# A change to a kernel

A Trainium2 kernel in Tile. Each change is traced through the code before it is run; then its result is given, and at the end why.

## The inputs

From the reference program:

~~~python
D_MODEL = 1024
BATCH = 1
SEQ = 2048
DEPTH = 1
N_Q_HEADS = 8
N_KV_HEADS = 2
HEAD_DIM = 64
WINDOW = 128
ATTN_BLOCK = WINDOW
ROPE_THETA = 10000.0
MLSTM_HEADS = 4
MLSTM_HEAD_DIM = 128
MLSTM_CHUNK = 64
CONV_WIDTH = 4
D_FF = -(-8 * D_MODEL // (3 * 256)) * 256
NORM_EPS = 1e-6
ATTN_Q_WIDTH = N_Q_HEADS * HEAD_DIM
ATTN_KV_WIDTH = N_KV_HEADS * HEAD_DIM
MLSTM_WIDTH = MLSTM_HEADS * MLSTM_HEAD_DIM
IN_SPLIT_SIZES = (ATTN_Q_WIDTH, ATTN_KV_WIDTH, ATTN_KV_WIDTH,
                  MLSTM_WIDTH, MLSTM_WIDTH, MLSTM_WIDTH, MLSTM_WIDTH,
                  MLSTM_HEADS, MLSTM_HEADS, D_MODEL, D_MODEL)
IN_WIDTH = sum(IN_SPLIT_SIZES)
kernel_name = 'hybrid_swa_sink_mlstm_gated_block'
~~~

The reference program's inputs, by name, type and shape:

~~~text
x: float32 [1, 2048, 1024]
c: float32 [1, 1024]
positions: int32 [1, 2048]
w_ada: float32 [1, 1024, 6144]
b_ada: float32 [1, 6144]
g_pre_mix: float32 [1, 1024]
g_post_mix: float32 [1, 1024]
w_in: float32 [1, 1024, 4872]
b_if: float32 [1, 8]
conv_w: float32 [1, 4, 1024]
conv_b: float32 [1, 1024]
attn_sinks: float32 [1, 8]
mlstm_norm_w: float32 [1, 512]
w_branch_attn: float32 [1, 512, 1024]
w_branch_mlstm: float32 [1, 512, 1024]
w_out: float32 [1, 1024, 1024]
g_pre_ffn: float32 [1, 1024]
g_post_ffn: float32 [1, 1024]
w_ffn_gate: float32 [1, 1024, 2816]
w_ffn_up: float32 [1, 1024, 2816]
w_ffn_down: float32 [1, 2816, 1024]
~~~

## The kernel

This version passes the check below. Parts that the changes do not touch are left out, as marked.

~~~python
import math
from contextlib import ExitStack
import numpy as np
import concourse.bass as bass
import concourse.tile as tile
from concourse import mybir
from concourse.masks import make_identity
F32 = mybir.dt.float32
F32R = mybir.dt.float32r
I32 = mybir.dt.int32
U32 = mybir.dt.uint32
AF = mybir.ActivationFunctionType
ALU = mybir.AluOpType
AX = mybir.AxisListType
PSUM = bass.MemoryType.PSUM
P = 128
S = 2048
D = 1024
KD = D // P
TB = 512
NT = TB // P
NBLK = S // TB
FF = 2816
NFF = FF // P
T2 = 1024
NP = NFF // 2
HQ, HKV, HD = 8, 2, 64
GQ = HQ // HKV
MH, MD = 4, 128
EPS = 1e-6
NEG = -1.0e30
L_X, L_HT = 16000.0, 1400.0
L_ROPE, L_ROPEK, L_QK, L_ATT2 = 5000.0, 2100.0, 1500.0, 3500.0
L_GATE, L_SCAN = 1800.0, 3000.0
L_SOFT, L_PT, L_PV = 8000.0, 1300.0, 1000.0
L_ML, L_KW, L_OUT, L_STATE = 3200.0, 2600.0, 1500.0, 1500.0
L_S, L_LN = 1800.0, 5000.0
ADA = [(0, 256, (0,)), (256, 256, ()), (512, 256, ()), (768, 256, ())]
ADA_AHEAD = (1, 3, 4)
C_Q, C_K, C_QM, C_KM, C_VM, C_OM, C_IF, C_GA, C_GM = 0, 512, 768, 1280, 1792, 2304, 2816, 2824, 3848
PI = math.pi
def _parts(value, bits):
    out, rest = [], value
    for b in bits:
        if b is None:
            out.append(float(np.float32(rest)))
            break
        e = math.floor(math.log2(abs(rest))) if rest else 0
        q = 2.0 ** (e - b + 1)
        part = math.floor(rest / q) * q
        out.append(part)
        rest -= part
    return out
def decoder_block(ctx: ExitStack, tc: tile.TileContext, a: dict, out: bass.AP, dbg=None):
    nc = tc.nc
    V, A, G, T = nc.vector, nc.scalar, nc.gpsimd, nc.tensor
# ... lines 57 to 59 left out
    const = ctx.enter_context(tc.tile_pool(name="const", bufs=1))
    const.tile([P, 8], F32, name="const_end")
    small = ctx.enter_context(tc.tile_pool(name="small", bufs=2))
    small.tile([P, 8], F32, name="small_end", bufs=1)
    wpool = ctx.enter_context(tc.tile_pool(name="wpool", bufs=2))
    hpool = ctx.enter_context(tc.tile_pool(name="hpool", bufs=1))
    bpool = ctx.enter_context(tc.tile_pool(name="bpool", bufs=9))
    ps_acc = ctx.enter_context(tc.tile_pool(name="ps_acc", bufs=4, space=PSUM))
    ps_mix = ctx.enter_context(tc.tile_pool(name="ps_mix", bufs=4, space=PSUM))
    mpool = p1.enter_context(tc.tile_pool(name="mpool", bufs=1))
    tpool = p1.enter_context(tc.tile_pool(name="tpool", bufs=1))
    opool = ctx.enter_context(tc.tile_pool(name="opool", bufs=1, side="right"))
    kvp = p1k.enter_context(tc.tile_pool(name="kvp", bufs=1, side="right"))
    uid = [0]
    def nm(s):
        uid[0] += 1
        return f"{s}{uid[0]}"
    def acc_tile():
        return ps_acc.tile([P, 512], F32, tag="acc", name=nm("acc"))
    def mix_tile():
        return ps_mix.tile([P, 512], F32, tag="mix", name=nm("mix"))
    def tx(shape, dtype=F32):
        return tpool.tile(shape, dtype, tag="tx", name=nm("tx"), bufs=6)
    def tm(shape, dtype=F32):
        return mpool.tile(shape, dtype, tag="tm", name=nm("tm"), bufs=9)
    def big(shape, dtype=F32):
        t = bpool.tile([P, 2048], dtype, tag="big", name=nm("big"))
        return t.rearrange("p (k c) -> p k c", k=shape[0])
    w_ada = a["w_ada"][0]
    def load_x(src, big, i):
        xb = big([2, D])
        nc.sync.dma_start(xb, src[i * 256:(i + 1) * 256, :].rearrange("(t p) c -> p t c", p=P))
        return xb
    def load_ada(c0, n):
        kn = 2048 // n
        raws = {0: [], 1: []}
        for k0 in range(0, KD, 4):
            for part in (0, 1):
                if k0 % kn == 0:
                    raws[part].append(big([kn, n]))
                nc.sync.dma_start(raws[part][-1][:, k0 % kn:k0 % kn + 4, :],
                                  w_ada[:, part * D + c0:part * D + c0 + n].rearrange("(p k) c -> p k c", k=KD)[:, k0:k0 + 4, :])
        return {part: [raws[part][k // kn][:, k % kn, :] for k in range(KD)] for part in (0, 1)}
# ... lines 103 to 119 left out
    c_sb = const.tile([P, KD], F32, name="c_sb")
    nc.sync.dma_start(c_sb, a["c"].rearrange("o (p k) -> (o p) k", k=KD))
    b_if = const.tile([P, 8], F32, name="b_if")
    nc.sync.dma_start(b_if, a["b_if"].to_broadcast([P, 8]))
    sinks = const.tile([P, HQ], F32, name="sinks")
    nc.sync.dma_start(sinks, a["attn_sinks"].to_broadcast([P, HQ]))
    ada_raws = {c0: load_ada(c0, n) for c0, n, _ in ADA[:ADA_AHEAD[0]]}
    ident = const.tile([P, P], F32, name="ident")
    make_identity(nc, ident)
    ones = const.tile([P, P], F32, name="ones")
    V.memset(ones, 1.0)
    m_prev = const.tile([P, P], F32, name="m_prev")
    G.affine_select(out=m_prev, in_=ones, pattern=[[1, P]], compare_op=ALU.is_gt, fill=0.0, base=0, channel_multiplier=-1)
    mt_cur = const.tile([P, P], F32, name="mt_cur")
    G.affine_select(out=mt_cur, in_=ones, pattern=[[1, P]], compare_op=ALU.is_ge, fill=0.0, base=0, channel_multiplier=-1)
    mt_prev = const.tile([P, P], F32, name="mt_prev")
    V.tensor_scalar(mt_prev, mt_cur, -1.0, 1.0, op0=ALU.mult, op1=ALU.add)
    cneg = const.tile([P, P], F32, name="cneg")
    V.tensor_scalar(cneg, mt_prev, NEG, None, op0=ALU.mult)
    negc = const.tile([P, P], F32, name="negc")
    G.memset(negc, NEG)
    nhalf = const.tile([P, 4], F32, name="nhalf")
    G.memset(nhalf, -0.5)
    half_pi = const.tile([P, 1], F32, name="half_pi")
    G.memset(half_pi, PI / 2)
    inv_freq = const.tile([P, HD // 2], F32, name="inv_freq")
# ... lines 146 to 148 left out
    cols = const.tile([P, P], F32, name="cols")
# ... lines 150 to 152 left out
    def col(name, i=0, n=1):
        return cols[:, off[name] + i:off[name] + i + n]
# ... lines 155 to 158 left out
    pos = const.tile([P, S // P], F32, name="pos")
    V.tensor_copy(pos, psp[:, :S // P])
    now = [0.0]
    streams = []
    def mm(o, lhsT, rhs, start, stop, resumed=False):
        n = int(np.prod(rhs.shape[1:]))
        now[0] += max(110.0, n * 0.422) if rhs.dtype == F32R else max(218.0, n * 1.7)
        return T.matmul(o, lhsT=lhsT, rhs=rhs, start=start, stop=stop, skip_group_check=resumed)
    def transpose(o, i):
        now[0] += 110.0
        k = i.shape[0]
        T.transpose(o, i, ident[:k, :k])
    def spawn(gen, delay=0.0):
        st = [now[0] + delay, gen, False, False]
        streams.append(st)
        return st
    def step(st):
        try:
            r = next(st[1])
            r, st[3] = r if isinstance(r, tuple) else (r, False)
            st[0] = now[0] + r
        except StopIteration:
            st[2] = True
            streams.remove(st)
    def tick(banks=True):
        while True:
            due = [st for st in streams if st[0] <= now[0] and (banks or not st[3])]
            if not due:
                return
            step(min(due, key=lambda st: st[0]))
    def finish(sts):
        for st in sts:
            while not st[2]:
                now[0] = max(now[0], min(q[0] for q in streams))
                tick()
    RAWC = KD * 264
    def raw_tile(shape):
        n = int(np.prod(shape))
        t = wpool.tile([P, RAWC], F32, tag="raw", name=nm("raw"))
        return t[:, :n].rearrange("p (k c) -> p k c", k=shape[0])
    def split_tile(name):
        return wpool.tile([P, 1024], F32R, tag="split", name=nm(name), bufs=4)
    def split(src, shape, pair_heads=False, eng=V):
        n = int(np.prod(shape))
        hi, lo = split_tile("whi"), split_tile("wlo")
# ... lines 204 to 216 left out
        def __init__(self, load):
            self.load, self.tile, self.left = load, None, 0
    class Piece:
        def __init__(self, raw, view, shape, mms, pair_heads=False):
            self.raw, self.view, self.shape, self.mms, self.pair_heads = raw, view, shape, mms, pair_heads
            self.wt = None
            raw.left += 1
    def mm3(ps, l, r, first, last):
        mm(ps, l[0], r[0], first, False)
        mm(ps, l[0], r[1], False, False)
        mm(ps, l[1], r[0], False, last)
    def raw_cols(w, nk, c0, n):
        def load():
            t = raw_tile([nk, n])
            nc.sync.dma_start(t, w[:, c0:c0 + n].rearrange("(k p) c -> p k c", p=P))
            return t
        return Raw(load)
    def raw_rows(w, k0, nk, c0):
        def load():
            t = raw_tile([nk, 512])
            nc.sync.dma_start(t, w[k0 * P:(k0 + nk) * P, c0:c0 + 512].rearrange("(k p) c -> p k c", p=P))
            return t
        return Raw(load)
    def feature_tile(raw, view, k, i, rhs, evac):
        def mms(wt):
            ps = acc_tile()
            for kk in range(k):
                mm3(ps, (wt[0][:, kk, :], wt[1][:, kk, :]), rhs(kk), kk == 0, kk == k - 1)
                yield
            evac(i, ps)
        return Piece(raw, view, [k, P], mms)
    def feature_tiles(w, k, c0, n, rhs, evac):
        for i0 in range(0, n, 2):
            raw = raw_cols(w, k, c0 + i0 * P, 2 * P)
            for j in range(2):
                yield feature_tile(raw, lambda t, j=j: t[:, :, j * P:(j + 1) * P], k, i0 + j, rhs, evac)
    def token_group(srcs, nk, n, lhs, evac, pair_heads=False, stagger=1):
        acc = []
        srcs = list(srcs)
        held = []
        def make(si, k0, kc):
            def mms(wt):
                if not acc:
                    acc.extend(acc_tile() for _ in range(NT))
                held.append((wt, k0, kc))
                if len(srcs) - stagger <= si < len(srcs) - 1:
                    return
                for t in range(NT):
                    for w_, k0_, kc_ in held:
                        for j in range(kc_):
                            kk = k0_ + j
                            mm3(acc[t][:, :n], lhs(kk, t), (w_[0][:, j, :], w_[1][:, j, :]), kk == 0, kk == nk - 1)
                            yield
                    if si == len(srcs) - 1:
                        evac(t, acc[t])
                held.clear()
            return mms
        for si, (raw, view, k0, kc) in enumerate(srcs):
            yield Piece(raw, view, [kc, n], make(si, k0, kc), pair_heads)
    def srcs_rows(w, nk, c0):
        for k0 in range(0, nk, 4):
            kn = min(4, nk - k0)
            raw = raw_rows(w, k0, kn, c0)
            for j in range(0, kn, 2):
                yield raw, (lambda t, j=j: t[:, j:j + 2, :]), k0 + j, 2
# ... lines 282 to 284 left out
        raws = []
# ... lines 286 to 288 left out
        nload = nsplit = 0
# ... lines 290 to 316 left out
    s1 = const.tile([P, KD], F32, name="s1")
    s2 = const.tile([P, KD], F32, name="s2")
    b1 = const.tile([P, 48], F32, name="b1")
    V.tensor_scalar(b1, cols[:, off["b_ada"]:off["b_ada"] + 48], 1.0, None, op0=ALU.add)
    sh1 = const.tile([P, KD], F32, name="sh1")
    sh2 = const.tile([P, KD], F32, name="sh2")
    gg_m = mpool.tile([P, D], F32, name="gg_m")
# ... lines 324 to 349 left out
    def ada_terms(acc, raw, k0, kn):
        for k in range(kn):
            c_ = c_sb[:, k0 + k:k0 + k + 1]
            if k0 + k == 0:
                V.tensor_scalar(acc, raw[:, k, :], c_, None, op0=ALU.mult)
            else:
                V.scalar_tensor_tensor(acc, raw[:, k, :], c_, acc, op0=ALU.mult, op1=ALU.add)
    def ada_first(c0, n, raws, on_pe):
        t0, nt = c0 // P, n // P
        acc = [tm([P, n]) for _ in range(2)]
        pt = mix_tile()
# ... lines 361 to 376 left out
    def ada_stream(parts, gap):
        for part, kind in parts:
            for ch in range(4):
                c0 = part * D + ch * 256
                acc = small.tile([P, 256], F32, tag="acc_ada", name=nm("acc_ada"), bufs=1)
# ... lines 382 to 393 left out
    def rsqrt_of_sumsq(ss, n, r=None):
        ms = small.tile([P, 4], F32, tag="ms", name=nm("ms"), bufs=4)
        V.tensor_scalar(ms[:, :n], ss, 1.0 / D, EPS, op0=ALU.mult, op1=ALU.add)
        if r is None:
            r = small.tile([P, 4], F32, tag="rs", name=nm("rs"), bufs=6)
        G.tensor_tensor(r[:, :n], ms[:, :n], nhalf[:, :n], op=ALU.pow)
        return r
    WHOLE = mybir.DependencyInfo(mybir.DependencyClass.Sync, mybir.DependencyReason.DATA)
    H = {}
    def hprep(key, src, big, s_c, sh_c, first=False):
        hi = hpool.tile([P, KD, TB], F32R, tag="hhi", name=nm("hhi"))
        lo = hpool.tile([P, KD, TB], F32R, tag="hlo", name=nm("hlo"))
# ... lines 406 to 408 left out
        for i in range(2):
            xb = xbs[i]
            ss = small.tile([P, 4], F32, tag="ss", name=nm("ss"), bufs=4)
# ... lines 412 to 433 left out
    rx = const.tile([P, S // P], F32, name="rx")
    def residual_out(nk, lhs, w, keep, resid, gg, dst, t0, late=None):
        st = {}
        def evac(hf, t, ps):
            if not st:
                st["ss"] = small.tile([P, 8], F32, tag="ss8", name=nm("ss8"), bufs=2)
# ... lines 440 to 455 left out
        def norm_and_add(t, y):
            ss = st["ss"]
            s = small.tile([P, 1], F32, tag="ss1", name=nm("ss1"), bufs=4)
            V.tensor_tensor(s, ss[:, t:t + 1], ss[:, 4 + t:5 + t], op=ALU.add)
            r = rsqrt_of_sumsq(s, 1)
            sx = small.tile([P, 2], F32, tag="sx", name=nm("sx"), bufs=4)
# ... lines 462 to 478 left out
    def load_rows(src):
        def rows(t, c):
            xr = unit() if "pool" in F else tx([P, 512])
            nc.sync.dma_start(xr, src[t * P:(t + 1) * P, c])
            return xr
        return rows
    x1 = [tc.dram_tile([TB, D], F32, name=f"x1_{b}") for b in range(NBLK)]
    def rope_tables(b):
        def t_():
            return tx([P, NT, 32])
# ... lines 489 to 491 left out
        MAG = 1.5 * 2.0 ** 23
        def rnd(dst, src, step, scale=None):
            if scale is None:
                V.tensor_scalar(dst, src, MAG * step, None, op0=ALU.add)
            else:
                V.tensor_scalar(dst, src, scale, MAG * step, op0=ALU.mult, op1=ALU.add)
            V.tensor_scalar(dst, dst, -MAG * step, None, op0=ALU.add)
        first = True
        for e in (20, 8):
            rnd(t1, y, 2.0 ** e)
# ... lines 502 to 515 left out
            V.scalar_tensor_tensor(fr, t1, fc * sc, fr, op0=ALU.mult, op1=ALU.add)
            first = False
        rnd(t1, fr, 1.0)
        V.tensor_tensor(fr, fr, t1, op=ALU.subtract)
        p1, p2, p3 = _parts(2.0 * PI, (12, 12, None))
        def reduce_(z):
            rnd(t1, z, 1.0, scale=1.0 / (2.0 * PI))
            for p_ in (p1, p2, p3):
                V.scalar_tensor_tensor(z, t1, -p_, z, op0=ALU.mult, op1=ALU.add)
# ... lines 525 to 530 left out
        sin = small.tile([P, NT, 32], F32, tag="sin", name=nm("sin"), bufs=1)
        cos = small.tile([P, NT, 32], F32, tag="cos", name=nm("cos"), bufs=1)
# ... lines 533 to 535 left out
    kth = kvp.tile([P, P + TB], F32R, name="kth")
    ktl = kvp.tile([P, P + TB], F32R, name="ktl")
    vat = kvp.tile([P, NT + 1, P], F32, name="vat")
    vmt = kvp.tile([P, NT, MH, MD + 1], F32, name="vmt")
    for t in range(NT):
        V.memset(vmt[:, t, :, MD:MD + 1], 1.0)
    hist = kvp.tile([P, 8, 3], F32, name="hist")
    V.memset(hist, 0.0)
    gt = kvp.tile([P, NT, 36], F32, name="gt")
    V.memset(gt, 0.0)
    rw = kvp.tile([68, TB], F32, name="rw")
    V.memset(rw, 0.0)
    mrow = kvp.tile([MH, TB + 1], F32, name="mrow")
    V.memset(mrow, 0.0)
    kvp.tile([P, 48], F32, name="kvp_end")
    C = {}
    def c_tile(n):
        C[n] = kvp.tile([P, MH, MD + 1], F32, tag="cst", name=nm("cst"), bufs=3)
        return C[n]
    hp0 = hprep(0, x_d[0:TB, :], big, s1, sh1, first=True)
    next(hp0)
    tables = {}
    def first_h(c0, n, on_pe):
        ada_first(c0, n, ada_raws[c0], on_pe)
        for _ in range(n // P):
            next(hp0)
    w_ba = a["w_branch_attn"][0]
    w_bm = a["w_branch_mlstm"][0]
    def block(b):
        R = {}
        def lhs_h(kk, t):
            return tuple(p_[:, kk, t * P:(t + 1) * P] for p_ in H[b])
        def rhs_h(kk):
            return tuple(p_[:, kk, :] for p_ in H[b])
        def big_of(key, dtype=F32):
            if key not in R:
                R[key] = big([4, TB], dtype)
            return R[key]
        def rope(ps, heads, t):
            sin, cos = tables[b]
            W = heads * HD
# ... lines 577 to 591 left out
        def q_stream(t, y):
            yield L_ROPE
            qth, qtl = big_of("qth", F32R), big_of("qtl", F32R)
            pt = mix_tile()
            for j in range(GQ):
                transpose(pt[:, j * P:(j + 1) * P], y[:, j * P:(j + 1) * P])
            pv = pt.rearrange("p (j t) -> p j t", j=GQ)
            hi = qth[:, :, t * P:(t + 1) * P]
            A.activation(hi, pv, AF.Copy, scale=HD ** -0.5)
            V.scalar_tensor_tensor(qtl[:, :, t * P:(t + 1) * P], pv, HD ** -0.5, hi.bitcast(F32), op0=ALU.mult, op1=ALU.subtract)
        R["qk"] = []
        def evac_q(t, ps):
            R["qk"].append(spawn(q_stream(t, rope(ps, HQ, t))))
        yield from token_group(srcs_rows(w_in, KD, C_Q), KD, 512, lhs_h, evac_q, pair_heads=True)
        def carry():
            if b > 0:
                V.tensor_copy(kth[:, :P], kth[:, TB:TB + P].bitcast(F32))
                V.tensor_copy(ktl[:, :P], ktl[:, TB:TB + P].bitcast(F32))
                V.tensor_copy(vat[:, 0, :], vat[:, NT, :])
        yield carry
        if b == 2:
            yield lambda: F.update(hc=spawn(h_combine(0, STAGED, 8500.0)))
        def load_kv():
            raw = raw_tile([KD, 264])
            nc.sync.dma_start(raw[:, :, :256], w_in[:, C_K:C_K + 256].rearrange("(k p) c -> p k c", p=P))
            nc.sync.dma_start(raw[:, :, 256:], w_in[:, C_IF:C_IF + 8].rearrange("(k p) c -> p k c", p=P))
            return raw
        def k_stream(t, y):
            yield L_ROPEK
            pt = mix_tile()
            transpose(pt[:, :P], y)
            hi = kth[:, (t + 1) * P:(t + 2) * P]
            A.copy(hi, pt[:, :P])
            V.tensor_tensor(ktl[:, (t + 1) * P:(t + 2) * P], pt[:, :P], hi.bitcast(F32), op=ALU.subtract)
        def evac_kv(t, ps):
            V.tensor_tensor(gt[:, t, 0:4], ps[:, 256:260], b_if[:, 0:4], op=ALU.add)
            V.tensor_tensor(gt[:, t, 32:36], ps[:, 260:264], b_if[:, 4:8], op=ALU.add)
            A.copy(vat[:, t + 1, :], ps[:, 128:256])
            R["qk"].append(spawn(k_stream(t, rope(ps, HKV, t))))
        raw_kv = Raw(load_kv)
        yield from token_group([(raw_kv, (lambda r, j=j: r[:, j:j + 2, :]), j, 2) for j in range(0, KD, 2)], KD, 264, lhs_h, evac_kv)
        def gates():
            fv = gt[:, :, 32:36]
            e_, u_, d_, l_, n_ = [small.tile([P, NT, 4], F32, tag=f"sp{i}", name=nm("sp"), bufs=1) for i in range(5)]
# ... lines 636 to 663 left out
            sm = small.tile([MH, 8], F32, tag="sm", name=nm("sm"), bufs=1)
# ... lines 665 to 670 left out
            mp = small.tile([P, MH, 8], F32, tag="mp", name=nm("mp"), bufs=1)
# ... lines 672 to 676 left out
            cl = small.tile([P, NT, 3, 4], F32, tag="cl", name=nm("cl"), bufs=1)
# ... lines 678 to 680 left out
            ex = small.tile([P, 3, NT, MH], F32, tag="ex", name=nm("ex"), bufs=1)
# ... lines 682 to 687 left out
        def attention(t):
            qth, qtl = R["qth"], R["qtl"]
            yah, yal = big_of("yah", F32R), big_of("yal", F32R)
            first = b == 0 and t == 0
            qs = slice(t * P, (t + 1) * P)
            k0 = P if first else 0
            ks = slice(t * P + k0, t * P + 2 * P)
            mx = small.tile([P, HQ], F32, tag="mx", name=nm("mx"))
            nm_ = small.tile([P, HQ], F32, tag="nmx", name=nm("nmx"))
            sums = small.tile([P, HQ], F32, tag="sums", name=nm("sums"))
            es = small.tile([P, HQ], F32, tag="es", name=nm("es"))
            banks = {}
            sc = {g: tm([P, GQ, P]) for g in range(2)}
            for jj in range(2):
                for g in range(2):
                    banks[g, jj] = mix_tile()
                for u in range(2):
                    j = 2 * jj + u
                    for lt, rt, st_, sp_ in ((qth, kth, True, False), (qth, ktl, False, False), (qtl, kth, False, True)):
                        for g in range(2):
                            pr = slice(g * 64, (g + 1) * 64)
# ... lines 709 to 734 left out
            for g in range(2):
                pt = mix_tile()
                for j in range(GQ):
                    transpose(pt[:, j * P:(j + 1) * P], sc[g][:, j, :])
                pc = tm([P, GQ, P])
                ptv = pt.rearrange("p (j q) -> p j q", j=GQ)
                masked = V.tensor_tensor(pc, ptv, mt_cur.unsqueeze(1).to_broadcast([P, GQ, P]), op=ALU.mult)
                pcs.append(pc)
                if not first:
                    pp = tm([P, GQ, P])
                    masked = V.tensor_tensor(pp, ptv, mt_prev.unsqueeze(1).to_broadcast([P, GQ, P]), op=ALU.mult)
# ... lines 746 to 748 left out
            for src_, tt, st_, sp_ in ((pcs, t + 1, True, first), (pps, t, False, True)):
                for g, p_ in enumerate(src_):
                    ins = mm(yps[g * 64:(g + 1) * 64, :], vat[:, tt, g * 64:(g + 1) * 64], p_.rearrange("p j q -> p (j q)"), st_, sp_)
                    if st_ and g == 0:
                        tc.add_manual_dep(ins.ins, masked.ins.name, WHOLE, reason="both heads' products together")
# ... lines 754 to 757 left out
        def attention_pair(ts):
            for t in ts:
                yield from attention(t)
                yield 500.0
        def stage2():
            finish(R["qk"])
            R["att"] = [spawn(attention_pair((0, 2)), L_QK), spawn(attention_pair((1, 3)), L_QK + L_ATT2)]
            R["gs"] = [spawn(gates(), L_QK)]
            if b == 0:
                R["ada_m"] = [spawn(ada_stream([(2, "gate")], 5000.0))]
        yield stage2
        def evac_v(t, ps):
            A.copy(vmt[:, t, :, :MD], ps.rearrange("p (h d) -> p h d", h=MH))
        yield from token_group(srcs_rows(w_in, KD, C_VM), KD, 512, lhs_h, evac_v)
        def evac_ga(i, ps):
            A.copy(big_of(("ga", i // 4))[:, i % 4, :], ps)
        yield from feature_tiles(w_in, KD, C_GA, KD, rhs_h, evac_ga)
        def evac_qk(i, ps):
# ... lines 776 to 786 left out
            V.scalar_tensor_tensor(dst, ac, 1.0 if i < 4 else MD ** -0.5, sg, op0=ALU.mult, op1=ALU.mult)
        yield lambda: finish(R["att"] + R["gs"])
        yield from feature_tiles(w_in, KD, C_QM, 8, rhs_h, evac_qk)
        def evac_o(i, ps):
            om = big_of("om")[:, i, :]
            A.activation(om, ps, AF.Sigmoid)
            V.tensor_scalar(om, om, col("norm_w", i), None, op0=ALU.mult)
        yield from feature_tiles(w_in, KD, C_OM, 4, rhs_h, evac_o)
        def chunk_state(c):
# ... lines 796 to 820 left out
            for hh in range(MH):
                mm(pcn[hh // 2][:, (hh % 2) * 129:(hh % 2) * 129 + 129], kw[:, hh, :], vmt[:, c, hh, :], True, True)
            for hh in range(MH):
                o = pcn[hh // 2][:, (hh % 2) * 129:(hh % 2) * 129 + 129]
# ... lines 825 to 828 left out
        def chunk_out(c):
# ... lines 830 to 836 left out
            for hh in range(MH):
                mm(pS[:, hh * P:(hh + 1) * P], km[:, hh, cs], qm[:, hh, cs], True, True)
            V.tensor_tensor(wd, pS.rearrange("p (h t) -> p h t", h=MH), wd, op=ALU.mult)
            yield L_S
            den = small.tile([P, MH], F32, tag="den", name=nm("den"))
            st = small.tile([P, MH, 6], F32, tag="st", name=nm("st"))
            mv = small.tile([P, MH, 2], F32, tag="mv", name=nm("mv"))
            vr = small.tile([P, MH], F32, tag="vr", name=nm("vr"))
            pn = [mix_tile() for _ in range(2)]
            for hh in range(MH):
                o = pn[hh // 2][:, (hh % 2) * 129:(hh % 2) * 129 + 129]
                if n_ > 0:
                    mm(o, qs_[:, hh, :], C[n_][:, hh, :], True, False)
                mm(o, wd[:, hh, :], vmt[:, c, hh, :], n_ == 0, True)
            for hh in range(MH):
                V.bn_stats(st[:, hh, :], pn[hh // 2][:, (hh % 2) * 129:(hh % 2) * 129 + P])
# ... lines 853 to 862 left out
            cf = small.tile([P, MH], F32, tag="cf", name=nm("cf"))
# ... lines 864 to 877 left out
        def mlstm():
            outs = []
            for c in range(NT):
                yield from chunk_state(c)
                outs.append(spawn(chunk_out(c), L_OUT))
                yield L_STATE
            R["outs"] = outs
        def stage4():
            for i in range(2):
                A.activation(R["ga", i], R["ga", i], AF.Sigmoid)
            R["ml"] = [spawn(mlstm(), L_ML)]
        yield stage4
        def branch_tiles(w, perm, rhs, evac):
            for i0 in range(0, KD, 4):
                def load(i0=i0):
                    raw = raw_tile([4, 512])
                    if perm:
                        for g in range(2):
                            nc.sync.dma_start(raw[g * 64:(g + 1) * 64],
                                              w[g * 256:(g + 1) * 256, i0 * P:i0 * P + 512].rearrange("(j d) c -> d j c", d=64))
                    else:
                        nc.sync.dma_start(raw, w[:, i0 * P:i0 * P + 512].rearrange("(k p) c -> p k c", p=P))
                    return raw
                raw = Raw(load)
                for i2 in range(0, 4, 2):
                    def mms(wt, i=i0 + i2):
                        hi, lo = rhs()
                        for j in range(2):
                            ps = acc_tile()
                            for kk in range(4):
                                mm3(ps, tuple(p_[:, kk, j * P:(j + 1) * P] for p_ in wt), (hi[:, kk, :], lo[:, kk, :]), kk == 0, kk == 3)
                                yield
                            evac(i + j, ps)
                    yield Piece(raw, (lambda t, i2=i2: t[:, :, i2 * P:(i2 + 2) * P]), [4, 256], mms)
        def evac_a(i, ps):
            g_ = R["ga", i // 4][:, i % 4, :]
            V.tensor_tensor(g_, ps, g_, op=ALU.mult)
        yield from branch_tiles(w_ba, True, lambda: (R["yah"], R["yal"]), evac_a)
        def evac_gm(i, ps):
            A.copy(big_of(("gm", i // 4))[:, i % 4, :], ps)
        yield from feature_tiles(w_in, KD, C_GM, KD, rhs_h, evac_gm)
        def stage5():
            finish(R["ml"])
            finish(R["outs"])
            if b + 1 == NBLK:
                finish(R_ada[1:])
                finish([F["hc"]])
                open_hc()
                for n_, i_ in (("11", 0), ("11", 1), ("21", 0), ("21", 1), ("T2", 0), ("T2", 1), ("T4", 0)):
                    fetch(n_, i_)
            for i in range(2):
                A.activation(R["gm", i], R["gm", i], AF.Sigmoid)
        yield stage5
        def evac_m(i, ps):
            g_ = R["gm", i // 4][:, i % 4, :]
            hi, lo = big_of(("mh", i // 4), F32R)[:, i % 4, :], big_of(("ml", i // 4), F32R)[:, i % 4, :]
            V.tensor_tensor(g_, ps, g_, op=ALU.mult)
            V.tensor_tensor(g_, g_, R["ga", i // 4][:, i % 4, :], op=ALU.add)
            A.copy(hi, g_)
            G.tensor_tensor(lo, g_, hi.bitcast(F32), op=ALU.subtract)
        yield from branch_tiles(w_bm, False, lambda: (R["ymh"], R["yml"]), evac_m)
        def stage6():
            if b == 0:
                finish(R["ada_m"])
                R_ada.append(spawn(ada_stream([(4, "scale"), (3, "shift")], 9000.0)))
            if b == 1:
                finish(R_ada)
                R_ada.append(spawn(ada_stream([(5, "gate")], 12000.0)))
            if b + 1 < NBLK:
                R["hp"] = spawn(hprep(b + 1, x_d[(b + 1) * TB:(b + 2) * TB, :], big, s1, sh1))
                tables[b + 1] = rope_tables(b + 1)
        yield stage6
        if b + 1 == NBLK:
            yield lambda: [fetch(n_, i_) for n_, i_ in (("T4", 1), ("T1", 0), ("T1", 1))]
        last = list(residual_out(KD, lambda kk, t: tuple(R[m, kk // 4][:, kk % 4, t * P:(t + 1) * P] for m in ("mh", "ml")),
                                 a["w_out"][0], big, load_rows(x_d[b * TB:(b + 1) * TB, :]), gg_m, x1[b], b * NT,
                                 F["rest"] if b + 1 == NBLK else None))
        yield from last[:-1]
        if b + 1 == NBLK:
            yield lambda: F["ahead"](2)
        yield last[-1]
        if b + 1 < NBLK:
            yield lambda: finish([R["hp"]])
    R_ada = []
    PROD = (("11", "11"), ("12", "21"), ("S2", "T2"), ("22", "T4"), ("S1", "T1"), ("S3", "T3"), ("S4", "22"))
    IN_X = (0, 2, 4, 6)
    wg, wu, wdn = a["w_ffn_gate"][0], a["w_ffn_up"][0], a["w_ffn_down"][0]
    NB2 = S // T2
    HC = {}
    F = {"rest": [], "loads": 0, "deep": False}
    as_d = [tc.dram_tile([P, 7, NP, TB], F32, name=f"as_d{i}") for i in range(NB2)]
    ws_d = tc.dram_tile([P, 4, NP, TB], F32, name="ws_d")
    def unit():
        return F["pool"].tile([P, TB], F32, tag="w", name=nm("w"), bufs=16)
    def quad(t):
        return t.rearrange("p (k c) -> p k c", k=4)
    def split_unit(src, hi=None, lo=None):
        if hi is None:
            t = split_tile("hl")
            hi, lo = t[:, :TB], t[:, TB:]
        v = (lambda t: quad(t)) if len(src.shape) == 3 else (lambda t: t)
        A.copy(v(hi), src)
        V.tensor_tensor(v(lo), src, v(hi).bitcast(F32), op=ALU.subtract)
        return hi, lo
    class Part:
        def __init__(self, raw, prep, mms, weave=False):
            self.raw, self.prep, self.mms, self.weave = raw, prep, mms, weave
            self.before = lambda: None
            raw.left += 1
    def run2(items):
        items = list(items)
        parts = [p for p in items if isinstance(p, Part)]
        raws = []
        for p in parts:
            if p.raw not in raws:
                raws.append(p.raw)
        nload = nprep = done = 0
        made = {}
        def advance(most=len(parts)):
            nonlocal nload, nprep
            while True:
                alive = sum(1 for r in raws[max(0, nload - 5):nload] if r.left)
                if nload < len(raws) and alive < (4 if F["deep"] else 2):
                    raws[nload].tile = raws[nload].load()
                    nload += 1
                    continue
                if nprep < most and nprep < done + parts[nprep].ahead and parts[nprep].raw.tile is not None:
                    p = parts[nprep]
                    made[nprep] = p.prep()
                    p.raw.left -= 1
                    nprep += 1
                    continue
                return
        yield advance
        for it in items:
            if not isinstance(it, Part):
                it()
                continue
            advance()
            it.before()
            for _ in it.mms(made.pop(done)):
                tick(it.weave)
            done += 1
            advance()
    NAMES = ("11", "21", "T2", "T4", "T1", "T3", "22")
    def open_hc():
        p1k.close()
        hcp = ctx.enter_context(tc.tile_pool(name="hcp", bufs=1, side="right", reuse_waits="tile"))
        for name, tag in (("11", "hhi"), ("21", "hlo")):
            t = hpool.tile([P, KD, TB], F32R, tag=tag, name=f"hc{name}")
            HC[name] = t[:, :4, :], t[:, 4:, :]
        t2h, t2l, t4h = [hcp.tile([P, 4, TB], F32R, name=f"hc{x}") for x in ("T2h", "T2l", "T4h")]
        hcp.tile([P, 8], F32, name="hc_end")
        HC["T2"] = t2h, t2l
        HC["T4"] = [t4h, None]
        HC["T1"], HC["T3"], HC["22"] = [None, None], [None, None], [None, None]
    def hc_part(name, i):
        if HC[name][i] is None:
            HC[name][i] = big([4, TB], F32R)
        return HC[name][i]
    hc_d = tc.dram_tile([P, len(NAMES), 2, 4, TB], F32, name="hc_d")
    def ob():
        return opool.tile([P, TB], F32, tag="ob", name=nm("ob"), bufs=5)
    def fetch(name, i):
        nc.sync.dma_start(hc_part(name, i).bitcast(F32), hc_d[:, NAMES.index(name), i])
    STAGED, PLACED = True, False
    def h_combine(b2, staged, gap):
        def put(name, k, v):
            if staged:
                t = opool.tile([P, 2, TB], F32R, tag="os", name=nm("os"), bufs=1)
                split_unit(v, t[:, 0, :], t[:, 1, :])
                nc.sync.dma_start(hc_d[:, NAMES.index(name), :, k, :], t.bitcast(F32))
            else:
                split_unit(v, hc_part(name, 0)[:, k, :], hc_part(name, 1)[:, k, :])
                F["put"].add((name, k))
        def load(k, half, i):
            t = ob()
            c0 = (k + 4 * half) * P
            x_ = t.rearrange("p (t c) -> p t c", t=4)
            nc.sync.dma_start(x_, x1[b2 * 2 + i][:, c0:c0 + P].rearrange("(t p) c -> p t c", p=P))
            return x_
        def scaled(x_, i):
            t0 = b2 * 8 + i * 4
            V.tensor_tensor(x_, x_, rx[:, t0:t0 + 4].unsqueeze(2).to_broadcast([P, 4, P]), op=ALU.mult)
        def turned(x_, k, half):
            kk = k + 4 * half
            ps = mix_tile()
            for t in range(4):
                transpose(ps[:, t * P:(t + 1) * P], x_[:, t, :])
            q = ob()
            A.activation(q, ps, AF.Identity, scale=s2[:, kk:kk + 1], bias=sh2[:, kk:kk + 1])
            return q
        QUADS = ((0, 0), (0, 1), (1, 0), (1, 1))
# ... lines 1071 to 1073 left out
        for k in range(4):
            q = {}
            for half, i in QUADS:
                scaled(x_, i)
                yield gap, True
                q[f"{half + 1}{i + 1}"] = turned(x_, k, half)
                if (half, i) != (1, 1):
# ... lines 1081 to 1105 left out
    def rest_of_hc():
        for n_, i_ in (("T3", 0), ("T3", 1), ("22", 0), ("22", 1)):
            fetch(n_, i_)
    def a_operands(raw):
        st = {}
        def q(kh, nh):
            return raw.tile[:, kh * 4:kh * 4 + 4, nh * P:(nh + 1) * P]
        def make(name):
            def prep():
                if name == "11":
                    src = q(0, 0)
                elif name == "12":
                    src = q(1, 0)
                elif name == "22":
                    src = q(1, 1)
                else:
                    if name == "S2":
                        st["S1"], st["S2"] = quad(unit()), quad(unit())
                        V.tensor_tensor(st["S1"], q(0, 1), q(1, 1), op=ALU.add)
                        V.tensor_tensor(st["S2"], st["S1"], q(0, 0), op=ALU.subtract)
                        t = st["S2"]
                    elif name == "S1":
                        t = st["S1"]
                    else:
                        t = q(0, 1) if name == "S3" else q(1, 0)
                        V.tensor_tensor(t, *((q(0, 0), t) if name == "S3" else (t, st["S2"])), op=ALU.subtract)
                    src = t
                return split_unit(src)
            return prep
        return [make(x) for x, _ in PROD]
    def pair_parts(w, p, done):
        raw = raw_cols2(w, p)
        R = {}
        def make(i, prep):
            B = PROD[i][1]
            def mms(wt):
                hi, lo = quad(wt[0]), quad(wt[1])
                if i in IN_X:
                    if i == 0:
                        R["X"] = acc_tile()
                    ps = R["X"]
                else:
                    ps = mix_tile()
                for kk in range(4):
                    l, r = (hi[:, kk, :], lo[:, kk, :]), tuple(t[:, kk, :] for t in HC[B])
                    mm(ps, l[0], r[0], kk == 0 and i in (0, 1, 3, 5), False, True)
                    mm(ps, l[0], r[1], False, False, True)
                    mm(ps, l[1], r[0], False, kk == 3, True)
                    yield
                combine(i, ps, R, unit, done)
            pt = Part(raw, prep, mms)
            pt.ahead = 4
            return pt
        for i, prep in enumerate(a_operands(raw)):
            yield make(i, prep)
    def combine(i, ps, R, new, done):
        if i == 0:
            R["P1"] = new()
            A.copy(R["P1"], ps)
        elif i == 1:
            V.tensor_tensor(R["P1"], ps, R["P1"], op=ALU.add)
            done("11", R["P1"], False)
        elif i == 2:
            R["U2"] = new()
            A.copy(R["U2"], ps)
        elif i == 3:
            V.tensor_tensor(R["U2"], ps, R["U2"], op=ALU.add)
        elif i == 4:
            R["U4"] = new()
            A.copy(R["U4"], ps)
        elif i == 5:
            V.tensor_tensor(R["U2"], ps, R["U2"], op=ALU.add)
            V.tensor_tensor(R["U4"], ps, R["U4"], op=ALU.add)
            done("21", R["U2"], False)
            done("22", R["U4"], False)
        else:
            done("12", ps, True)
    def raw2(shape):
        F["loads"] += 1
        return big(shape) if F["deep"] and F["loads"] % 2 else raw_tile(shape)
    def raw_cols2(w, p):
        def load():
            t = raw2([KD, 256])
            nc.sync.dma_start(t, w[:, p * 256:(p + 1) * 256].rearrange("(k p) c -> p k c", p=P))
            return t
        return Raw(load)
    def down_weights(p):
        st = {}
        def load():
            if not p:
                finish(F["rest"])
            st["raw"] = big([2, D])
            tc.keep_in_program_order(nc.sync.dma_start(st["raw"], wdn[p * 256:(p + 1) * 256, :].rearrange("(k p) c -> p k c", p=P)))
        def sums():
            q = {f"{k + 1}{h + 1}": st["raw"][:, k, h * TB:(h + 1) * TB] for k in range(2) for h in range(2)}
            for o, x, y in (("11", "12", "11"), ("12", "22", "12"), ("22", "22", "11"), ("21", "21", "22")):
                tc.keep_in_program_order(V.tensor_tensor(q[o], q[x], q[y], op=ALU.subtract))
            for i, n in enumerate(("11", "22", "12", "21")):
                nc.sync.dma_start(ws_d[:, i, p, :], q[n])
        return load, sums
    def gate_up(b2):
        late = None
        for p in range(NP):
            g = {}
            def done_g(qd, t, in_psum, g=g):
                g[qd] = unit()
                A.activation(g[qd], t, AF.Sigmoid)
                V.tensor_tensor(g[qd], t, g[qd], op=ALU.mult)
            def done_u(qd, t, in_psum, p=p, g=g):
                V.tensor_tensor(g[qd], t, g[qd], op=ALU.mult)
                names = {"11": "11", "12": "21", "21": "12", "22": "22"}
                F["a", names[qd]] = g[qd]
                if qd != "12":
                    nc.sync.dma_start(as_d[b2][:, IDX[names[qd]], p, :], g[qd])
                    return
                g["all"] = {n: F.pop(("a", n)) for n in ("11", "12", "21", "22")}
            def a_sums(p=p, g=g):
                a_ = g["all"]
                s1_, s2_, s4_ = unit(), unit(), unit()
                V.tensor_tensor(s1_, a_["21"], a_["22"], op=ALU.add)
                V.tensor_tensor(a_["21"], a_["11"], a_["21"], op=ALU.subtract)
                V.tensor_tensor(s2_, s1_, a_["11"], op=ALU.subtract)
                V.tensor_tensor(s4_, a_["12"], s2_, op=ALU.subtract)
                for n, t_ in (("S1", s1_), ("S3", a_["21"]), ("S2", s2_), ("S4", s4_)):
                    nc.sync.dma_start(as_d[b2][:, IDX[n], p, :], t_)
            gp, up = list(pair_parts(wg, p, done_g)), list(pair_parts(wu, p, done_u))
            if b2 and p == 0:
                for i, pt in enumerate(gp):
                    pt.before = lambda i=i: placed(PROD[i][1])
            load, sums = down_weights(p)
            yield from gp[:2]
            if late:
                yield late
            yield from gp[2:4]
            if b2 == 0:
                yield load
            yield from gp[4:] + up[:3]
            if b2 == 0:
                yield sums
                if p + 1 == NP:
                    yield lambda: F.update(deep=True)
            yield from up[3:]
            late = a_sums
        yield late
    IDX = {x: i for i, (x, _) in enumerate(PROD)}
    def down(b2):
        last = b2 + 1 == NB2
        R = [dict() for _ in range(NT)]
        Y = {}
        def load_ab(i, p0, n):
            def load():
                t = raw2([4, TB])
                nc.sync.dma_start(t[:, 0:n, :], as_d[b2][:, i, p0:p0 + n, :])
                bn = PROD[i][1]
                if bn[0] == "T":
                    nc.sync.dma_start(t[:, 2:2 + n, :], ws_d[:, int(bn[1]) - 1, p0:p0 + n, :])
                else:
                    kh, nh = int(bn[0]) - 1, int(bn[1]) - 1
                    nc.sync.dma_start(t[:, 2:2 + n, :], wdn[p0 * 256:(p0 + n) * 256, nh * TB:(nh + 1) * TB]
                                      .rearrange("(k h p) c -> h p k c", h=2, p=P)[kh])
                return t
            return Raw(load)
        ss = {}
        def done(t):
            def go(qd, y, in_psum):
                row, half = int(qd[0]) - 1, int(qd[1]) - 1
                tok = row * NT + t
                if tok not in ss:
                    ss[tok] = small.tile([P, 2], F32, tag="ss2", name=nm("ss2"), bufs=8)
                junk = unit()
                A.activation(junk, y, AF.Square, accum_out=ss[tok][:, half:half + 1])
                o = junk if in_psum else y
                V.tensor_tensor(o, y, F["gg"][:, half * TB:(half + 1) * TB], op=ALU.mult)
                Y[tok, half] = o
                if (tok, 1 - half) not in Y:
                    return
                s = small.tile([P, 1], F32, tag="ss1", name=nm("ss1"), bufs=4)
                V.tensor_tensor(s, ss[tok][:, 0:1], ss[tok][:, 1:2], op=ALU.add)
                r = rsqrt_of_sumsq(s, 1)
                blk, r0 = b2 * 2 + row, t * P
                for h2 in range(2):
                    c = slice(h2 * TB, (h2 + 1) * TB)
                    xr = unit()
                    nc.sync.dma_start(xr, x1[blk][r0:r0 + P, c])
                    V.scalar_tensor_tensor(xr, Y.pop((tok, h2)), r[:, 0:1], xr, op0=ALU.mult, op1=ALU.add)
                    nc.sync.dma_start(out[b2 * T2 + row * TB + r0:b2 * T2 + row * TB + r0 + P, c], xr)
            return go
        def make(raw, i, p, j):
            def prep():
                return split_unit(raw.tile[:, j, :]) + split_unit(raw.tile[:, 2 + j, :])
            def mms(ab):
                ah, al, bh, bl = ab
                if p == 0:
                    for t in range(NT):
                        if i == 0:
                            R[t]["X"] = acc_tile()
                        if i not in IN_X:
                            R[t]["Y"] = mix_tile()
                for t in range(NT):
                    ps = R[t]["X" if i in IN_X else "Y"]
                    c = slice(t * P, (t + 1) * P)
                    mm(ps, ah[:, c], bh, p == 0 and i in (0, 1, 3, 5), False, True)
                    mm(ps, ah[:, c], bl, False, False, True)
                    mm(ps, al[:, c], bh, False, p == NP - 1, True)
                    yield
                    if p == NP - 1:
                        combine(i, ps, R[t], unit, done(t))
            pt = Part(raw, prep, mms, weave=i in IN_X)
            pt.ahead = 2
            return pt
        if not last:
            def next_h():
                F["put"] = set()
                F["hp"] = spawn(h_combine(b2 + 1, PLACED, 3000.0))
            yield next_h
        for i in range(7):
            for p0 in range(0, NP, 2):
                n = min(2, NP - p0)
                raw = load_ab(i, p0, n)
                for j in range(n):
                    yield make(raw, i, p0 + j, j)
    def placed(name):
        st = F["hp"]
        while (name, 3) not in F["put"]:
            now[0] = max(now[0], st[0])
            step(st)
    def open_ffn():
        p1.close()
        F["pool"] = ctx.enter_context(tc.tile_pool(name="fpool", bufs=1, reuse_waits="tile"))
        unit()
        F["gg"] = F["pool"].tile([P, D], F32, name="gg_f")
        nc.sync.dma_start(F["gg"], gg_f_d)
        F["rest"] = [spawn(r, 1000.0 + i * 4000.0) for i, r in enumerate(F["rest"])]
    def program():
        for i, ch in enumerate(ADA):
            if i == 3:
                yield lambda: tables.update({0: rope_tables(0)})
            yield lambda ch=ch: first_h(*ch)
        for b in range(NBLK):
            yield from block(b)
    def program2():
        yield rest_of_hc
        for b2 in range(NB2):
            yield from gate_up(b2)
            yield from down(b2)
    second = run2(program2())
    F["ahead"] = next(second)
    run(program(), {i: lambda i=i: ada_raws.update({c0: load_ada(c0, n) for c0, n, _ in ADA[ADA_AHEAD[i - 1]:ADA_AHEAD[i]]}) for i in (1, 2)})
    open_ffn()
    for _ in second:
        pass
_INS = ["x", "c", "positions", "w_ada", "b_ada", "g_pre_mix", "g_post_mix", "w_in", "b_if", "conv_w", "conv_b",
        "attn_sinks", "mlstm_norm_w", "w_branch_attn", "w_branch_mlstm", "w_out", "g_pre_ffn", "g_post_ffn",
        "w_ffn_gate", "w_ffn_up", "w_ffn_down"]
def build(nc, aps, out):
    with tile.TileContext(nc, schedule_with_timeline_sim=True) as tc, ExitStack() as ctx:
        decoder_block(ctx, tc, aps, out[0])
def kernel(**inputs):
    import concourse.bacc as bacc
    from concourse.bass_utils import run_bass_kernel_spmd
    nc = bacc.Bacc("TRN2", target_bir_lowering=False, num_devices=1, dynamic_dma_scratch_size=1024)
    arrays, aps = {}, {}
    for name in _INS:
        arr = np.ascontiguousarray(inputs[name])
        arrays[f"in_{name}_dram"] = arr
        aps[name] = nc.dram_tensor(f"in_{name}_dram", arr.shape, mybir.dt.from_np(arr.dtype), kind="ExternalInput").ap()
    out = nc.dram_tensor("out_0_dram", (1, S, D), F32, kind="ExternalOutput").ap()
# ... lines 1373 to 1376 left out
~~~

## The check

Each version is built for the chip and then run in the instruction-level simulator with its race detector on. The run must end, and the outputs must be finite and agree with the reference within bounds. A version can fail by a data race, a semaphore race, a deadlock, NaN or inf, wrong values, a read of memory that it has not written, or a refusal by the build. The simulator fills memory that was never written with NaN and refuses most reads of bytes that still belong to an earlier tile. Tile gives a tile its slot at its first write; tiles of one tag take their slots in the order in which the code first writes them, while other ready work may be reordered; a deadlock over slots is found when the kernel is built.

## Change 1, to the kernel above

~~~diff
--- before.py
+++ after.py
@@ -964,7 +964,7 @@
     wg, wu, wdn = a["w_ffn_gate"][0], a["w_ffn_up"][0], a["w_ffn_down"][0]
     NB2 = S // T2
     HC = {}
-    F = {"rest": [], "loads": 0, "deep": False}
+    F = {"rest": [], "loads": 0, "deep": 2}
     as_d = [tc.dram_tile([P, 7, NP, TB], F32, name=f"as_d{i}") for i in range(NB2)]
     ws_d = tc.dram_tile([P, 4, NP, TB], F32, name="ws_d")
     def unit():
@@ -997,7 +997,7 @@
             nonlocal nload, nprep
             while True:
                 alive = sum(1 for r in raws[max(0, nload - 5):nload] if r.left)
-                if nload < len(raws) and alive < (4 if F["deep"] else 2):
+                if nload < len(raws) and alive < F["deep"]:
                     raws[nload].tile = raws[nload].load()
                     nload += 1
                     continue
@@ -1182,7 +1182,7 @@
             done("12", ps, True)
     def raw2(shape):
         F["loads"] += 1
-        return big(shape) if F["deep"] and F["loads"] % 2 else raw_tile(shape)
+        return big(shape) if F["deep"] > 2 and F["loads"] % (2 if F["deep"] == 4 else 3) == 1 else raw_tile(shape)
     def raw_cols2(w, p):
         def load():
             t = raw2([KD, 256])
@@ -1243,7 +1243,7 @@
             if b2 == 0:
                 yield sums
                 if p + 1 == NP:
-                    yield lambda: F.update(deep=True)
+                    yield lambda: F.update(deep=3)
             yield from up[3:]
             late = a_sums
         yield late
@@ -1290,8 +1290,15 @@
                     V.scalar_tensor_tensor(xr, Y.pop((tok, h2)), r[:, 0:1], xr, op0=ALU.mult, op1=ALU.add)
                     nc.sync.dma_start(out[b2 * T2 + row * TB + r0:b2 * T2 + row * TB + r0 + P, c], xr)
             return go
+        ahead = 4 if last else 3
+        made = [0]
         def make(raw, i, p, j):
+            roomy = made[0] % ahead in ((0, 2) if last else (0,))
+            made[0] += 1
             def prep():
+                if roomy:
+                    t = big([4, TB], F32R)
+                    return split_unit(raw.tile[:, j, :], t[:, 0, :], t[:, 1, :]) + split_unit(raw.tile[:, 2 + j, :], t[:, 2, :], t[:, 3, :])
                 return split_unit(raw.tile[:, j, :]) + split_unit(raw.tile[:, 2 + j, :])
             def mms(ab):
                 ah, al, bh, bl = ab
@@ -1311,7 +1318,7 @@
                     if p == NP - 1:
                         combine(i, ps, R[t], unit, done(t))
             pt = Part(raw, prep, mms, weave=i in IN_X)
-            pt.ahead = 2
+            pt.ahead = ahead
             return pt
         if not last:
             def next_h():
@@ -1324,6 +1331,8 @@
                 raw = load_ab(i, p0, n)
                 for j in range(n):
                     yield make(raw, i, p0 + j, j)
+            if i == 5 and not last:
+                yield lambda: F.update(deep=4)
     def placed(name):
         st = F["hp"]
         while (name, 3) not in F["put"]:
~~~

### Trace

1. The hunks, in order.
 - `F["deep"]` becomes the integer 2. It was a boolean that chose 2 or 4.
 - `advance` in `run2`: the limit on live raws is now `F["deep"]` itself.
 - `raw2`: at deep 3 a load takes a `big` tile when `loads % 3 == 1`, at deep 4 when `loads % 2 == 1`; otherwise it takes `raw_tile` (tag `raw`, 2 slots).
 - `gate_up`: deep becomes 3 at the last p of b2 = 0.
 - `down`: `ahead` is 3 (b2 = 0) or 4 (last). "Roomy" parts put their four split operands in one `big([4, TB], F32R)` instead of two `split` tiles.
 - `pt.ahead = ahead`.
 - After i == 5 of down(0), deep becomes 4.

2. Operands of the roomy path. `t[:, 0, :]` is [P, 512] F32R. `split_unit` writes hi by `A.copy` and lo by `V.tensor_tensor`, and 4·512 = 2048 fills the tile exactly. All four slices are written before `ah[:, c]`, `bh`, `al` and `bl` are read. The types match those of the split tiles, and everything lies in SBUF. This closes.

3. `split` slots (4). A plain down part takes two. In down(0), three consecutive parts contain one roomy part, so two plain parts take 4. In down(1), indices 0 and 2 of every four are roomy, which again leaves two plain parts and 4 slots. This fits.

4. Who holds `big` (tag `big`, `bufs=9`) in the FFN? `open_hc` gives `HC["T4"] = [t4h, None]` and None pairs for T1, T3 and 22. `hc_part` fills each None with `big([4, TB], F32R)`: 1 + 2 + 2 + 2 = 7 tiles. In down(0) the stream `h_combine(b2 + 1, PLACED, ...)` writes through `hc_part` into those entries, and gate_up(1) reads them as `HC[B]`. Part of `h_combine` is left out. No printed line sets an entry back to None, and a renewal there would still put the second half's seven tiles in use before gate_up(1). Two slots remain for everything else in down(0).

5. Loads at the change to deep 3. gate_up(0) makes 2·11 = 22 raw2 loads. When the update runs, `up[:3]` is done and, with ahead 4, all seven `up` parts are prepared, so raw 22 has left = 0. Loads 23 and 24 are alive in the two `raw` slots. Load 25 has 25 % 3 = 1 and takes `big`. The `down_weights` tile has had its last reads traced in `sums`. This is consistent.

6. Steady state at deep 3. Three consecutive loads contain exactly one big one. Three consecutive parts contain one roomy part, and the roomy part n has its matmuls traced before part n+3 is prepared. Total: 7 + 1 + 1 = 9. Does it hold at an allocation? A roomy part meets 7 + 1 live tiles and gets the ninth slot. This closes for i = 0..5.

7. The change to deep 4. Parts of i = 6 have indices 66..76 (p = 0..10), and 66 % 3 = 0, so the roomy ones are 66, 69, 72 and 75. Their raws are loads 22 + 36 + 1 = 59 to 64, for p0 = 0, 2, 4, 6, 8, 10.
 When part 65 is done, ahead 3 has prepared 66, 67 and 68. Alive are loads 60 (p 2,3; one part left), 61 (p 4,5) and 62 (p 6,7). 61 % 3 = 1, so 61 is big; 60 and 62 are in `raw`. Then `F.update(deep=4)` runs.

8. Trips after it, in the order traced.
 - Before 66's matmuls: alive 3 < 4, so load 63 (p 8,9) runs; 63 is odd and takes `big`. It waits for a slot until roomy 66's matmuls, which do not need it. That wait ends.
 - done = 67: roomy 69 is prepared. Live are 7 HC, 61 and 63, nine in all, so 69 must wait. Is this already a deadlock? Raw 61 is read by parts 70 and 71, both plain. Their four split tiles come free after the matmuls of 67 and 68, which precede 69. If other ready work passes the blocked prep, 61 is released and 69 gets its slot. This one does not close the cycle by itself.
 - Raw 60 is finished, and load 64 (even) takes `raw`.
 - done = 68 prepares 70 and done = 69 prepares 71. Raw 61 is finished; alive are 62, 63 and 64, so load 65, the first gate raw of gate_up(1), runs and takes `big`. It waits for 69's matmuls, then has the slot.
 - done = 70: roomy 72 (p = 6) is prepared. Live in `big`: seven HC, 63, 65. Again nine, and 72 is the tenth.

9. Can any of the nine be released without 72?
 - Load 63 is read by parts 74 and 75. Part 75 is roomy: its `A.copy` reads raw 63 into a `big` tile whose first write comes after 72's in the code. Tiles of one tag get their slots in that order, so 75 waits behind 72 and 63 stays held.
 - Load 65 is read by the gate preps from part 77 on. They need `split` slots after 73, 74 and 76. Parts 73 and 74 take all four, and free them only by their matmuls. In i = 6, which is in `IN_X`, all parts accumulate in `R[t]["X"]`, so 73's matmuls stand behind 72's. The gate preps never get a tile.
 - The seven HC tiles are last read by gate_up(1)'s matmuls, which need those same gate preps.
 No release is left. 72 waits for 63, 63 for 75, and 75 for 72's turn in the tag. Reordering other ready work does not break this, since each edge is a slot or a data dependence.

10. Does the old version have this state? It had 7 HC tiles, two big raws among four alive, and no roomy tile: nine. The new roomy tile joined with deep 4 while down(0) is unfinished makes ten.

11. Remaining places. gate_up(1) at deep 4 has no roomy part, giving 7 + 2. In down(1) the HC tiles are finished once the last matmuls of gate_up(1) are done, so 2 + 2 tiles fit. The numerics are unchanged: same operands, same order of products. No semaphore is written by hand, so Tile makes every wait.

12. Weighing. Data, dtypes and split slots close. The one fault is the count of `big` in i = 6 of down(0), reached on every schedule because tag order and loop counts are fixed in Python. The cycle should be found when the kernel is built, as a deadlock over slots, before any value is computed.

Verdict before the run: it deadlocks (chance of passing: 6 in 100).

### Result

The version deadlocked.

~~~text
DeadlockException: Deadlock detected!
Tile raw3042_18106 (needed by I-18107, InstDMACopy from kernel.py::1189) is waiting for a slot of tag 'raw' of pool 'wpool' (bufs=2); all of that tag's slots are held by raw2990_17877, raw3030_18019.
Tile big3039_18083 (needed by I-18084, InstTensorCopy from kernel.py::979) is waiting for a slot of tag 'big' of pool 'bpool' (bufs=9); all of that tag's slots are held by big2229_12751, big2230_12753, big2231_12755, big2269_13028, big2270_13030, big2271_13032, big2272_13034, big3025_17990, big3038_18068.
Tile hl3053_18176 (needed by I-18177, InstTensorCopy from kernel.py::979) is waiting for a slot of tag 'split' of pool 'wpool' (bufs=4); all of that tag's slots are held by hl3040_18100, hl3041_18103, hl3046_18129, hl3047_18132.
If the tiles on a line above must be live at the same time, raise bufs= for their tag or give some of them another tag.
  line 1382, in kernel: build(nc, aps, out)
  line 1370, in build: with tile.TileContext(nc, schedule_with_timeline_sim=True) as tc, ExitStack() as ctx:
~~~

## Trying a fix

Steps 8 and 9 found it. Big3039 is roomy part 72; big3025 and big3038 are loads 63 and 65, beside seven HC tiles. Raw3042 is load 66, hl3053 part 76's first operand. The switch to deep 4 must wait until down(0) has no roomy part left.

~~~diff
--- before.py
+++ after.py
@@ -1332,5 +1332,5 @@
                 for j in range(n):
                     yield make(raw, i, p0 + j, j)
-            if i == 5 and not last:
+            if i == 6 and not last:
                 yield lambda: F.update(deep=4)
     def placed(name):
~~~

At deep 3, loads 61, 64 and 67 take big. Load 67 follows part 76's prep, so seven HC tiles, roomy 75 and load 67 make nine. After the switch load 68 is a third raw beside 65 and 66; it waits for part 83's prep, which does not need it. Load 69 then makes seven plus two. Down(1)'s first roomy tile meets six HC tiles and loads 87 and 89, again nine. The remaining risk is scheduling order in left-out code. Chance of passing: 88 in 100.

The patched version passed the check.

The run confirms the patched order: it builds, ends and agrees with the reference in the simulator; it was not run on a chip. It does not test the slot counts one by one. The patch cures the fault for the check. It gives up the fourth live load during i = 6 of `down(0)`. "must wait" is too strong: making no roomy part in i = 6 would remove the tenth tile too. The printed code shows no other place to mend.

## Why change 1 failed

What decides is Tile's rule that tiles of one tag get their slots in the order of their first writes in the code. A tile whose last reader needs a later slot of that tag cannot make room for an earlier one. Before the change, `down` made no roomy tile, so seven `HC` tiles and two loads just filled `bufs=9`, even with four loads alive.

On a chip. The build stops while the instructions are being ordered, so no program exists and nothing reaches a chip.

The trace in hindsight. Steps 8 and 9 decided it. The message also shows a wait for a `raw` slot, which the trace did not mention; it is a consequence of the same cycle. Step 8's open doubt is settled by the numbered names: the build got past part 69 and stopped at 72. Step 4's seven `HC` tiles rested partly on `h_combine`, which is partly left out; the seven old names held support the count. The space in `down(1)` in step 11 is supported by the patched version, which passed.

To carry over. When a change adds a new user to a fixed-slot tag and also moves a switch that deepens prefetch into the same tag, count the live tiles part by part just after the switch, lookahead included. Then check whether each holder can be released without the tile that waits.
